# A change to a kernel

A Trainium2 kernel in Tile. Each change is traced through the code before it is run; then its result is given, and at the end why.

## The inputs

From the reference program:

~~~python
D_MODEL = 1024
BATCH = 1
SEQ = 2048
DEPTH = 1
CHUNK = 64
D_MIX = D_MODEL
D_ATT = D_MIX // 2
N_ATT_HEADS = 8
ATT_HEAD_DIM = D_ATT // N_ATT_HEADS
LEFT_CHUNKS = 8
BAND = (LEFT_CHUNKS + 1) * CHUNK
REL_CLIP = 128
D_GLA_V = D_MIX - D_ATT
N_GLA_HEADS = 4
D_GLA_K = D_GLA_V // 2
GLA_HEAD_K = D_GLA_K // N_GLA_HEADS
GLA_HEAD_V = D_GLA_V // N_GLA_HEADS
GLA_LOW_RANK = 16
GLA_TAU = 16.0
D_PLE = 256
LN_EPS = 1e-5
RMS_EPS = 1e-6
DEEPNORM_ALPHA = (2.0 * DEPTH) ** 0.25
DEEPNORM_BETA = (8.0 * DEPTH) ** -0.25
D_IN_PROJ = 4 * D_ATT + 2 * D_GLA_K + 2 * D_GLA_V + GLA_LOW_RANK
kernel_name = "hymba_chunked_attn_gla_deepnorm"
_first_inputs = setup_inputs
_narrow_inputs = setup_inputs
~~~

The reference program's inputs, by name, type and shape:

~~~text
x: float32 [1, 2048, 1024]
p: float32 [1, 1, 2048, 256]
ln_in_g: float32 [1024]
ln_in_b: float32 [1024]
w_in: float32 [1, 1024, 3600]
w_gla_gate: float32 [1, 16, 256]
b_gla_gate: float32 [1, 256]
rel_bias: float32 [1, 8, 257]
gla_norm_g: float32 [1, 4, 128]
w_out: float32 [1, 1024, 1024]
w_ple: float32 [1, 256, 1024]
w_ple_gate: float32 [1, 1024, 1024]
b_ple_gate: float32 [1, 1024]
ln_g: float32 [1, 1024]
ln_b: float32 [1, 1024]
~~~

## The kernel

This version passes the check below. Parts that the changes do not touch are left out, as marked.

~~~python
import heapq
from contextlib import ExitStack
import numpy as np
import concourse.bacc as bacc
import concourse.bass as bass
import concourse.tile as tile
from concourse import mybir
from concourse._compat import with_exitstack
from concourse.bass_utils import run_bass_kernel_spmd
import concourse._compat as _compat
def _quiet(msg, *args, **kwargs):
    kwargs.pop("level", None)
_compat.warn_once_per_call_stack = _quiet
_compat.log.warn_once_per_call_stack = _quiet
try:
    bass.log.warn_once_per_call_stack = _quiet
except Exception:
    pass
F32 = mybir.dt.float32
F32R = mybir.dt.float32r
I32 = mybir.dt.int32
AF = mybir.ActivationFunctionType
OP = mybir.AluOpType
AX = mybir.AxisListType
NEG = -1e30
ALPHA = 2.0 ** 0.25
NU = 61
DELAY = 1
LN_EPS = 1e-5
RMS_EPS = 1e-6
TAU_INV = 1.0 / 16.0
QSCALE = 0.125
@with_exitstack
def hymba_layer_kernel(
    ctx: ExitStack,
    tc: tile.TileContext,
    x: bass.AP,
    p: bass.AP,
    wi: bass.AP,
    wv: bass.AP,
    wo: bass.AP,
    wpg: bass.AP,
    wple: bass.AP,
    vec: bass.AP,
    lnrow: bass.AP,
    relr: bass.AP,
    wgate: bass.AP,
    out: bass.AP,
):
    nc = tc.nc
    seq = x.shape[0]
    NSB = seq // 1024
    base = ctx.enter_context(tc.tile_pool(name="base", bufs=1))
    pool_w = ctx.enter_context(tc.tile_pool(name="pool_w", bufs=8))
    pool_r = ctx.enter_context(tc.tile_pool(name="pool_r", bufs=2))
    pool_u = ctx.enter_context(tc.tile_pool(name="pool_u", bufs=NU))
    pool_p = ctx.enter_context(tc.tile_pool(name="pool_p", bufs=5))
    pool_t = ctx.enter_context(tc.tile_pool(name="pool_t", bufs=4))
    small = ctx.enter_context(tc.tile_pool(name="small", bufs=4))
    dram = ctx.enter_context(tc.tile_pool(name="dram", bufs=1, space=bass.MemoryType.DRAM))
    pproj = ctx.enter_context(tc.tile_pool(name="pproj", bufs=2, space=bass.MemoryType.PSUM))
    ptp = ctx.enter_context(tc.tile_pool(name="ptp", bufs=1, space=bass.MemoryType.PSUM))
    def U(name, dt=F32):
        return pool_u.tile([128, 512], dt, name=name, tag="u")
    clock = {"t": 0, "n": 0}
    pend = []
    lazy = []
    sides = []
    def defer(n, fn, heap=pend):
        clock["n"] += 1
        heapq.heappush(heap, (clock["t"] + n, clock["n"], fn))
    def run_pend(limit, heap=pend):
        while heap and heap[0][0] <= limit:
            heapq.heappop(heap)[2]()
    def step(sd):
        try:
            w = next(sd["gen"])
            sd["due"] += (1 if w is None else w) * sd["scale"]
            sd["done"] += 1
            if sd["done"] == sd["limit"]:
                sd["over"] = True
        except StopIteration:
            sd["over"] = True
    def tick():
        clock["t"] += 1
        run_pend(clock["t"])
        run_pend(clock["t"], lazy)
        for sd in list(sides):
            while not sd["over"] and sd["due"] <= clock["t"]:
                step(sd)
    def set_side(gen, scale=1.0, delay=0.0, limit=None, carry=False):
        sides.append({"gen": gen, "scale": scale, "due": clock["t"] + 1 + delay, "done": 0,
                      "limit": limit, "over": False, "carry": carry})
    def end_sides(every=False):
        for sd in list(sides):
            while not sd["over"] and (every or not sd["carry"]):
                step(sd)
        sides[:] = [sd for sd in sides if not sd["over"]]
    def end_pend():
        run_pend(1 << 60)
    hT_hi = [[None, None] for _ in range(8)]
    hT_lo = [[None, None] for _ in range(8)]
    mix = [[None, None] for _ in range(8)]
    ident = base.tile([128, 128], F32, name="ident")
    anti = base.tile([128, 128], F32, name="anti")
    jp = U("jp", I32)[:, 0:128]
    nc.gpsimd.iota(jp, pattern=[[1, 128]], base=0, channel_multiplier=-1)
    nc.gpsimd.tensor_scalar(ident, jp, 0.0, None, op0=OP.is_equal)
    nc.vector.tensor_scalar(anti, jp, 0.0, None, op0=OP.is_lt)
    nc.vector.memset(anti[64:128, 0:64], 0.0)
    vecs = base.tile([128, 30], F32, name="vecs")
    nc.sync.dma_start(vecs, vec)
    lng, lnb = vecs[:, 0:8], vecs[:, 8:16]
    gnorm, bgate = vecs[:, 24:28], vecs[:, 28:30]
    hbpg = base.tile([128, 8], F32, name="hbpg")
    nc.vector.tensor_scalar(hbpg, vecs[:, 16:24], 0.5, None, op0=OP.mult)
    nhalf = base.tile([128, 8], F32, name="nhalf")
    nc.vector.memset(nhalf, -0.5)
    state = [[base.tile([128, 128], F32, name=f"st{s}_{i}") for i in range(2)] for s in range(2)]
    for s in range(2):
        nc.vector.memset(state[s][0], 0.0)
    wgt = base.tile([128, 256], F32R, name="wgt")
    def copy_split(src, hi, lo, lo_eng):
        nc.vector.tensor_copy(hi, src)
        lo_eng.tensor_tensor(lo, src, hi.bitcast(F32), op=OP.subtract)
    def rstd_of(var, eps, n):
        v1 = small.tile([128, 4], F32, name="v1")
        nc.vector.tensor_scalar(v1[:, :n], var, eps, None, op0=OP.add)
        r = small.tile([128, 4], F32, name="rstd")
        nc.gpsimd.tensor_tensor(r[:, :n], v1[:, :n], nhalf[:, :n], op=OP.pow)
        return r
    def x_load(sb, g, blocks=range(4)):
        xs = []
        for b in blocks:
            t0 = sb * 1024 + g * 512 + b * 128
            xs.append([U("x"), U("x")])
            for hf in range(2):
                nc.sync.dma_start(xs[-1][hf], x[t0:t0 + 128, hf * 512:(hf + 1) * 512])
        return xs
    def pair_stat(sts):
        mv = small.tile([128, 2, 2], F32, name="bmv2")
        for b, st in enumerate(sts):
            nc.vector.bn_aggr(mv[:, b, :], st)
        return mv, rstd_of(mv[:, :len(sts), 1], LN_EPS, len(sts))
    def pair_nm(mv, r, n=2):
        nm = small.tile([128, 2], F32, name="nmr2")
        nc.vector.scalar_tensor_tensor(nm[:, :n], mv[:, :n, 0], -1.0, r[:, :n], op0=OP.mult, op1=OP.mult)
        return nm
    def x_stat(xs, blocks):
        sts = []
        for b in blocks:
            st = small.tile([128, 2, 6], F32, name="bst")
            for i, h in enumerate(xs[b]):
                nc.vector.bn_stats(st[:, i, :], h)
            sts.append(st)
            yield
        mr = pair_stat(sts)
        yield
        nm = pair_nm(*mr, len(sts))
        yield mr[1], nm
    def x_half(t, r, nm, b, eng):
        if eng is nc.scalar:
            nc.scalar.activation(t, t, AF.Identity, bias=nm[:, b:b + 1], scale=r[:, b:b + 1])
        else:
            eng.tensor_scalar(t, t, r[:, b:b + 1], nm[:, b:b + 1], op0=OP.mult, op1=OP.add)
    def x_norm(xs, on_act=False):
        for b in range(4):
            st = small.tile([128, 2, 6], F32, name="bst")
            for i, h in enumerate(xs[b]):
                nc.vector.bn_stats(st[:, i, :], h)
            mv = small.tile([128, 2], F32, name="bmv")
            nc.vector.bn_aggr(mv, st)
            r = rstd_of(mv[:, 1:2], LN_EPS, 1)
            yield
            if on_act:
                nm = small.tile([128, 1], F32, name="nmr")
                nc.vector.scalar_tensor_tensor(nm, mv[:, 0:1], -1.0, r[:, 0:1], op0=OP.mult, op1=OP.mult)
# ... lines 178 to 204 left out
    def w_cols(i):
        return order[i].shape[1] * order[i].shape[2]
    def w_tile(pool, dt, i, name, tag="w"):
        return pool.tile([128, 1088], dt, name=name, tag=tag)[:, 0:w_cols(i)].rearrange(
            "p (k c) -> p k c", c=order[i].shape[2])
    def w_flat(t):
        return t.rearrange("p k c -> p (k c)").bitcast(F32)
    def first_use(i):
        return keys.index(keys[i]) == i
    def w_load(i, pool=pool_r, tag="r"):
        if i >= len(order) or i in wt or not first_use(i):
            return
        if pool is pool_t:
            t = pool_t.tile([128, 6, 256], F32, name="wraw", tag="t").rearrange("p a b -> p (a b)")
            wt[i] = t[:, 0:w_cols(i)].rearrange("p (k c) -> p k c", c=order[i].shape[2])
        else:
            wt[i] = w_tile(pool, F32, i, "wraw", tag)
        queued.append(nc.sync.dma_start(wt[i], order[i]).ins)
    def w_fetch(i):
        wt[i] = w_tile(pool_w, F32R, i, "whi"), w_tile(pool_w, F32R, i, "wlo")
        for n in range(2):
            nc.sync.dma_start(w_flat(wt[i][n]), kept[keys[i]][n])
    def w_keep(i):
        if keys.count(keys[i]) > 1:
            kept[keys[i]] = d = dram.tile([2, 128, w_cols(i)], F32, name="wkept%d" % i)
            for n in range(2):
                nc.sync.dma_start(d[n], w_flat(wt[i][n]))
    def w_split(i, part=None):
# ... lines 233 to 236 left out
        if not isinstance(wt[i], tuple):
# ... lines 238 to 241 left out
            else:
                nc.scalar.activation(hi, raw, AF.Copy)
            wt[i] = (raw, hi, None)
        if part in (None, "lo"):
# ... lines 246 to 250 left out
    def w_next(i):
        def rest():
            w_split(i)
            w_load(i + 2)
        w_split(i, "act")
        defer(2, rest, lazy)
    def w_done(i):
        del wt[i]
        defer(DELAY, lambda: w_next(i + 4), lazy)
    def gemm(i, ks, c0, rhs, evac, last, cols=slice(0, 512), ps=None, lo_last=False):
        w_split(i)
        hi, lo = wt[i]
        if ps is None:
            ps = pproj.tile([128, 512], F32, name="proj")
# ... lines 265 to 279 left out
    def h_rhs(g):
        return lambda k: (hT_hi[k][g], hT_lo[k][g])
    AQ, AK, AV, AG, GQ, GK, GV, GG = 0, 4, 8, 12, 16, 18, 20, 24
# ... lines 283 to 285 left out
    I = lambda *ns: [("i", n) for n in ns]
# ... lines 287 to 300 left out
    def take(n):
        c = cur[0]
        cur[0] += n
        return list(range(c, c + n))
    def load_rows():
        rows = []
        for i in range(2):
            for hf in range(2):
                t = pool_p.tile([128, 640], F32, name="rows", tag="p")
                nc.sync.dma_start(t[:, 0:512], bass.AP(
                    tensor=lnrow.tensor, offset=lnrow.offset + i * 1024 + hf * 512,
                    ap=[[0, 128], [1, 512]]))
                rows.append(t[:, 0:512])
        return rows
    def ln_store(sb, g, b, hf, y, rows, eng, mul=None):
        (mul or nc.vector).tensor_tensor(y, y, rows[hf], op=OP.mult)
        eng.tensor_tensor(y, y, rows[2 + hf], op=OP.add)
        ln_put(sb, g, b, hf, y)
    def ln_put(sb, g, b, hf, y):
        t0 = sb * 1024 + g * 512 + b * 128
        nc.sync.dma_start(out[t0:t0 + 128, hf * 512:(hf + 1) * 512], y)
    def ln_out(sb, g, rows, ys, pst):
        for b in range(4):
            st = small.tile([128, 2, 6], F32, name="bst")
# ... lines 325 to 333 left out
            mv = small.tile([128, 2], F32, name="bmv")
            nc.vector.bn_aggr(mv, st)
            nm = small.tile([128, 1], F32, name="nmu")
# ... lines 337 to 343 left out
            for hf in range(2):
                nc.vector.scalar_tensor_tensor(y[hf], y[hf], r[:, 0:1], rows[hf],
                                               op0=OP.mult, op1=OP.mult)
                nc.vector.tensor_tensor(y[hf], y[hf], rows[2 + hf], op=OP.add)
                ln_put(sb, g, b, hf, y[hf])
            yield
    def ln_last(sb, g, rows, ys, pst):
        st = [small.tile([128, 8, 6], F32, name="bst8") for _ in range(4)]
        y = [[U("ysb"), U("ysb")] for _ in range(4)]
        pss = {}
        def part(b, ks, ps):
            c = lambda k: slice(k % 4 * 128, k % 4 * 128 + 128)
            for k in ks:
                nc.tensor.transpose(ps[:, c(k)], ys[k][:, b * 128:(b + 1) * 128], ident)
            for k in ks:
                nc.vector.bn_stats(st[b][:, k, :], ps[:, c(k)])
        sc = {}
        def scale(b0):
            mv, r = pair_stat(st[b0:b0 + 2])
            nm = pair_nm(mv, r)
            for b in range(2):
                sc[b0 + b] = mv[:, b, 0:1], r[:, b:b + 1], nm[:, b:b + 1]
        def norm(b, hf):
            src = pss[b] if hf else y[b][0]
            nc.scalar.activation(y[b][hf], src, AF.Identity, bias=sc[b][2], scale=sc[b][1])
        def fin(b, hf):
            norm(b, hf)
            ln_store(sb, g, b, hf, y[b][hf], rows, nc.vector)
        for b in range(4):
            ps = pst(0)
            part(b, range(4), ps)
            nc.scalar.activation(y[b][0], ps, AF.Copy)
            yield 2.4
        for b in range(2):
# ... lines 378 to 395 left out
        yield 100
        TT = lambda eng, b, hf, i, op: eng.tensor_tensor(y[b][hf], y[b][hf], rows[2 * i + hf], op=op)
        for k in (6, 7):
            for b in range(2, 4):
                part(b, [k], pss[b])
        mv, r = pair_stat(st[2:])
        for b in range(2):
            nc.vector.scalar_tensor_tensor(y[2 + b][1], pss[2 + b], mv[:, b, 0:1], rows[1],
                                           op0=OP.subtract, op1=OP.mult)
        nm = pair_nm(mv, r)
        for b in range(2):
            nc.scalar.activation(y[2 + b][0], y[2 + b][0], AF.Identity, bias=nm[:, b:b + 1], scale=r[:, b:b + 1])
        for b in range(2):
            nc.vector.scalar_tensor_tensor(y[2 + b][1], y[2 + b][1], r[:, b:b + 1], rows[3],
                                           op0=OP.mult, op1=OP.add)
            ln_put(sb, g, 2 + b, 1, y[2 + b][1])
        for b in range(2, 4):
            TT(nc.vector, b, 0, 0, OP.mult)
            TT(nc.vector, b, 0, 1, OP.add)
            ln_put(sb, g, b, 0, y[b][0])
    def silu_evac(ps, k, g, first):
        t = U("t")
        nc.scalar.activation(t, ps, AF.Tanh, scale=0.5)
        if first:
            mix[k][g] = U("mix")
            nc.vector.scalar_tensor_tensor(mix[k][g], t, 1.0, ps, op0=OP.add, op1=OP.mult)
        else:
            nc.vector.scalar_tensor_tensor(t, t, 1.0, ps, op0=OP.add, op1=OP.mult)
            nc.vector.scalar_tensor_tensor(mix[k][g], t, 0.5, mix[k][g], op0=OP.mult, op1=OP.mult)
    Fd = dram.tile([8, 64, 768], F32, name="relrows")
    khist = dram.tile([4, 2, 128, 512], F32, name="khist")
    pled = dram.tile([8, 128, 512], F32, name="pled")
    vhist = dram.tile([2, 4, 2, 128, 512], F32, name="vhist")
    def rel_load():
        ext = pool_t.tile([128, 6, 256], F32, name="ext", tag="t").rearrange("p a b -> p (a b)")[0:8, 0:768]
        nc.sync.dma_start(ext[:, 511:767], relr[:, 0:256])
        return ext
    def rel_rows(ext):
        nc.vector.memset(ext[:, 767:768], 0.0)
        nc.vector.tensor_copy(ext[:, 0:511], ext[:, 511:512].to_broadcast([8, 511]))
        nc.scalar.dma_start(Fd, ext[:, None, :].to_broadcast([8, 64, 768]))
    def gla_phase(sb):
        es = ExitStack()
        gps = es.enter_context(tc.tile_pool(name="glaps", bufs=1, space=bass.MemoryType.PSUM))
        glrT = [U("glrT", F32R), U("glrT", F32R)]
        for t in glrT:
            nc.gpsimd.memset(t.bitcast(F32), 0.0)
        att = []
        ps_tp = lambda: ptp.tile([128, 512], F32, name="tp")
        ps_kv = lambda: gps.tile([128, 512], F32, name="kvp")
        ins = {}
        def ev_q(u):
            def ev(ps):
                ins[u, "q"] = U("gq")
                nc.scalar.activation(ins[u, "q"], ps, AF.Copy, scale=QSCALE)
            return ev
        def ev_k(u):
            def ev(ps):
                ins[u, "k"] = U("gk")
                nc.scalar.activation(ins[u, "k"], ps, AF.Copy)
            return ev
        def gemm_v(i, u, b0, lo_last=False, last=False):
            g = u % 2
            w_split(i)
            w_split(i + 1)
            nw = max(256, order[i].shape[2])
            W = [wt[i + n] if nw > 256 else [t.rearrange("p (k a) c -> p k (a c)", a=2) for t in wt[i + n]]
                 for n in range(2)]
            if b0 == 0:
                ins[u, "v"] = [U("gv").rearrange("p (b c) -> p b c", c=256) for _ in range(2)]
                if nw > 256:
                    ins[u, "g"] = U("glr")
            j = 0
            for b in (b0, b0 + 1):
                if nw > 256 or b == b0:
                    ps = pproj.tile([128, 512], F32, name="proj")
                c0 = 0 if nw > 256 else b % 2 * 256
                job = [[(k, hT_hi, 0), (k, hT_lo, 0), (k, hT_hi, 1)] for k in range(8)]
                if lo_last:
                    job = [x[:2] for x in job] + [x[2:] for x in job]
                job = sum(job, [])
                for n, (k, h, m) in enumerate(job):
                    nc.tensor.matmul(ps[:, c0:c0 + nw], lhsT=h[k][g][:, b * 128:(b + 1) * 128],
                                     rhs=W[k // 4][m][:, k % 4, :], start=(n == 0), stop=(n == 23))
                    j += 1
                    if j % 8 == 0:
                        tick()
                if nw > 256:
                    defer(1, lambda ps=ps, b=b: ev_vg(ps, u, b))
            if last:
                w_done(i)
                w_done(i + 1)
            if nw == 256:
                v = ins[u, "v"][b0 // 2].rearrange("p b c -> p (b c)")
                defer(1, lambda: nc.scalar.activation(v, ps, AF.Copy))
        def ev_vg(ps, u, b):
            v, gl = ins[u, "v"][b // 2][:, b % 2, :], ins[u, "g"]
            nc.scalar.activation(v, ps[:, 0:256], AF.Copy)
            nc.scalar.activation(gl[:, b * 16:b * 16 + 16], ps[:, 256:272], AF.Copy)
            if b == 3:
                defer(3, lambda: ev_g(u % 2, gl))
        def ev_g(g, gl):
            p2 = ps_tp()
            for b in range(4):
                nc.tensor.transpose(p2[0:16, b * 128:(b + 1) * 128], gl[:, b * 16:b * 16 + 16], ident)
            hl = glrT[g]
            nc.scalar.activation(hl[0:16, :], p2[0:16, :], AF.Copy)
            nc.scalar.activation(hl[64:80, :], p2[0:16, :], AF.Copy)
            nc.vector.tensor_tensor(hl[32:48, :], p2[0:16, :], hl[0:16, :].bitcast(F32), op=OP.subtract)
        half = [slice(0, 64), slice(64, 128)]
        gated = {}
        def gates(s, g):
            eL, en, L, kd = (U(n) for n in ("eL", "en", "L", "kd"))
            z = ps_tp()
            nc.tensor.matmul(z, lhsT=wgt[:, s * 128:(s + 1) * 128], rhs=glrT[g], start=True, stop=True)
            bg = bgate[:, s:s + 1]
            yield 1
            nc.scalar.activation(eL, z, AF.Abs, bias=bg)
            nc.scalar.activation(eL, eL, AF.Exp, scale=-1.0)
            nc.vector.tensor_scalar(en, z, bg, 0.0, op0=OP.add, op1=OP.min)
            yield 2
            nc.scalar.activation(eL, eL, AF.Ln, bias=1.0)
            yield 2.2
            nc.vector.tensor_tensor(en, en, eL, op=OP.subtract)
            nc.vector.tensor_tensor_scan(L, mask, en, 0.0, OP.mult, OP.add)
            yield 1.5
            nc.scalar.activation(eL, L, AF.Exp, scale=TAU_INV)
            nc.scalar.activation(en, L, AF.Exp, scale=-TAU_INV)
            Le = c42(L)[:, :, :, 63]
            W = small.tile([128, 4, 2], F32, name="W")
            nc.vector.tensor_tensor(W[:, :, 0], Le[:, :, 0], Le[:, :, 1], op=OP.add)
            nc.vector.tensor_copy(W[:, :, 1], Le[:, :, 1])
            dA = small.tile([128, 4, 2], F32, name="dA")
            yield 1.2
            kn = pool_t.tile([128, 6, 256], F32, name="kn", tag="t").rearrange(
                "p a b -> p (a b)")[:, 0:768].rearrange("p (b a t) -> p b a t", b=4, a=3)
            nc.vector.tensor_tensor(c42(kd), W[:, :, :, None].to_broadcast([128, 4, 2, 64]), c42(L),
                                    op=OP.subtract)
            nc.vector.tensor_tensor(kn[:, :, 1, :], Le[:, :, 0:1].to_broadcast([128, 4, 64]),
                                    c42(L)[:, :, 0, :], op=OP.subtract)
            nc.scalar.activation(dA[:, :, 0], W[:, :, 0], AF.Exp, scale=TAU_INV)
            nc.scalar.activation(dA[:, :, 1], Le[:, :, 0], AF.Exp, scale=TAU_INV)
            yield 1.5
            nc.scalar.activation(kd, kd, AF.Exp, scale=TAU_INV)
            nc.scalar.activation(kn[:, :, 1, :], kn[:, :, 1, :], AF.Exp, scale=TAU_INV)
            gated[s, g] = eL, en, kd, kn, dA
        def c42(t):
            return t.rearrange("p (b c t) -> p b c t", c=2, t=64)
        def unit(s, g, before):
            yield from before
            u = 2 * s + g
            q, k = ins.pop((u, "q")), ins.pop((u, "k"))
            v = ins.pop((u, "v"))
            eL, en, kd, kn, dA = gated.pop((s, g))
            qf, kf, qp, qn = (U(n) for n in ("qf", "kf", "qp", "qn"))
            nc.vector.tensor_tensor(kd, kd, k, op=OP.mult)
            nc.vector.tensor_tensor(qf, q, eL, op=OP.mult)
            yield 2
            nc.vector.tensor_tensor(kn[:, :, 0:3:2, :], c42(k), c42(en), op=OP.mult)
            nc.vector.tensor_tensor(kn[:, :, 1, :], kn[:, :, 1, :], c42(k)[:, :, 0, :], op=OP.mult)
            p2 = ps_kv()
            for b in range(4):
                nc.tensor.transpose(p2[:, b * 128:(b + 1) * 128], kd[:, b * 128:(b + 1) * 128], ident)
            kdT = U("kdT")
            nc.scalar.activation(kdT, p2, AF.Copy)
            yield 1.5
            nc.vector.tensor_tensor(qn, q, en, op=OP.mult)
            nc.vector.tensor_tensor(kf, k, eL, op=OP.mult)
            yield 1
            kv = ps_kv()
            for b in range(4):
                for h, r in enumerate(half):
                    nc.tensor.matmul(kv[r, b * 128:(b + 1) * 128],
                                     lhsT=kdT[:, b * 128 + 64 * h:b * 128 + 64 * h + 64],
                                     rhs=v[b // 2][:, b % 2, h * 128:(h + 1) * 128], start=True, stop=True)
            kvs = U("kvs")
            nc.scalar.activation(kvs, kv, AF.Copy)
            sts = fixed("sts").rearrange("p (b d) -> p b d", d=128)
            st = [state[s][g], sts[:, 0, :], sts[:, 1, :], sts[:, 2, :], state[s][1 - g]]
            nc.vector.tensor_copy(c42(qp)[:, :, 0, :], c42(qf)[:, :, 0, :])
            nc.vector.tensor_tensor(c42(qp)[:, :, 1, :], c42(qf)[:, :, 1, :],
                                    dA[:, :, 1:2].to_broadcast([128, 4, 64]), op=OP.mult)
            for b in range(4):
                nc.vector.scalar_tensor_tensor(st[b + 1], st[b], dA[:, b, 0:1], kvs[:, b * 128:(b + 1) * 128],
                                               op0=OP.mult, op1=OP.add)
            yield 2
            C = [gps.tile([128, 4, 128], F32, name=f"CN{h}") for h in range(2)]
            N = [gps.tile([128, 4, 128], F32, name=f"O{h}")[:, :, 0:64] for h in range(2)]
            for b in range(4):
                t0 = b * 128
                for c, o, t in ((0, 0, 0), (2, 1, 1), (1, 0, 1)):
                    for h, r in enumerate(half):
                        nc.tensor.matmul(C[h][half[o], b, t * 64:t * 64 + 64], lhsT=kn[r, b, c, :],
                                         rhs=qf[r, t0 + t * 64:t0 + t * 64 + 64], start=True, stop=True)
                for o in range(2):
                    t1 = slice(t0 + o * 64, t0 + o * 64 + 64)
                    for h, r in enumerate(half):
                        nc.tensor.matmul(N[h][half[o], b, :], lhsT=kf[r, t1], rhs=qn[r, t1],
                                         start=True, stop=True)
            for h in range(2):
                nc.scalar.activation(att[h][half[0]], C[h][half[0]], AF.Copy)
                nc.scalar.activation(att[h][half[1], :, 64:128], C[h][half[1], :, 64:128], AF.Copy)
            for h in range(2):
                for o, r in enumerate(half):
                    c = slice(64 * o, 64 * o + 64)
                    nc.vector.copy_predicated(att[h][r, :, c],
                                              anti.bitcast(I32)[r, None, c].to_broadcast([64, 4, 64]),
                                              N[h][r])
            yield 4
            O = [gps.tile([128, 4, 128], F32, name=f"O{h}") for h in range(2)]
            for b in range(4):
                for h, r in enumerate(half):
                    nc.tensor.matmul(O[h][:, b, :], lhsT=qp[r, b * 128:(b + 1) * 128], rhs=st[b][r, :],
                                     start=(b == 0), stop=False, skip_group_check=True)
            for b in range(4):
                for h in range(2):
                    nc.tensor.matmul(O[h][:, b, :], lhsT=att[h][:, b, :],
                                     rhs=v[b // 2][:, b % 2, h * 128:(h + 1) * 128],
                                     start=False, stop=True, skip_group_check=True)
            yield 1
            set_side(tail(s, g, O), carry=True)
        def tail(s, g, O):
            sq = [U(f"sq{h}").rearrange("p (b d) -> p b d", b=4) for h in range(2)]
            for h in range(2):
                nc.scalar.activation(sq[h], O[h], AF.Square)
            yield 2
            rs = []
            for h in range(2):
                ss = small.tile([128, 4], F32, name="ss")
                nc.vector.tensor_reduce(ss, sq[h], axis=AX.X, op=OP.add)
                nc.vector.tensor_scalar(ss, ss, 1.0 / 128.0, None, op0=OP.mult)
                rs.append(rstd_of(ss, RMS_EPS, 4))
            yield 4
            for h in range(2):
                nc.vector.tensor_tensor(sq[h], O[h], rs[h][:, :, None].to_broadcast([128, 4, 128]),
                                        op=OP.mult)
            yield 3
            for h in range(2):
                p2 = gps.tile([128, 4, 128], F32, name=f"O{h}").rearrange("p a b -> p (a b)")
                for b in range(4):
                    nc.tensor.transpose(p2[:, b * 128:(b + 1) * 128], sq[h][:, b, :], ident)
                mix[4 + 2 * s + h][g] = U("mix")
                nc.scalar.activation(mix[4 + 2 * s + h][g], p2, AF.Copy,
                                     scale=gnorm[:, 2 * s + h:2 * s + h + 1])
                yield 2
        a = take(4)
        b4 = take(4)
        gg = take(2)
        def four(idx, s, g):
            u = 2 * s + g
            for b0 in (0, 2):
                gemm_v(idx[0], u, b0, last=(g == 1 and b0 == 2))
            gemm(idx[2], 8, 0, h_rhs(g), ev_q(u), g == 1)
            gemm(idx[3], 8, 0, h_rhs(g), ev_k(u), g == 1)
        def head(idx):
            names = ("O0", "O1", "tp")
            n = [0]
            def bank():
                n[0] += 1
                m = names[n[0] % 3]
                return ps_tp() if m == "tp" else gps.tile([128, 4, 128], F32, name=m).rearrange(
                    "p a b -> p (a b)")
            pss = [gps.tile([128, 4, 128], F32, name=f"CN{i}").rearrange("p a b -> p (a b)")
                    for i in range(2)]
            lo, hi = slice(0, 256), slice(256, 512)
            E = mybir.EngineType
            xs = edge["x0"]
            def side():
                yield from ln_T(0, xs, bank, range(2, 4))
                for b0 in (0, 2):
                    for v in x_stat(edge["x"], (b0, b0 + 1)):
                        pass
                    yield
                    for b in range(2):
                        for hf in range(2):
                            x_half(edge["x"][b0 + b][hf], *v, b, nc.scalar)
                    yield
                wgr = gate.pop()
                for r in (0, 32, 64):
                    r = slice(r, r + 16)
                    nc.vector.tensor_copy(wgt[r, :], wgr[r, :])
                nc.vector.tensor_tensor(wgt[r, :], wgr[r, :], wgt[r, :].bitcast(F32), op=OP.subtract)
                rel_rows(edge.pop("ext"))
                for _ in ln_T(1, edge["x"], bank):
                    yield 2
            F = edge["f"]
            V = idx[:2]
            pT = {}
            def p_T():
                for k in range(2):
                    ps = bank()
                    for b in range(4):
                        nc.tensor.transpose(ps[:, b * 128:(b + 1) * 128],
                                            edge["p0"][b // 2][:, b % 2 * 256 + k * 128:b % 2 * 256 + k * 128 + 128],
                                            ident)
                    pT[k] = U("pTh", F32R), U("pTl", F32R)
                    nc.scalar.activation(pT[k][0], ps, AF.Copy)
                    nc.vector.tensor_tensor(pT[k][1], ps, pT[k][0].bitcast(F32), op=OP.subtract)
            def ev_f(s):
                def ev(ps):
                    t = U("ple")
                    nc.scalar.activation(t, ps, AF.Copy)
                    nc.sync.dma_start(pled[s], t)
                return ev
            def first():
                st = [x_stat(xs, (b,)) for b in range(2)]
                for _ in range(2):
                    next(st[0])
                yield
                next(st[1])
                r, nm = next(st[0])
                next(st[1])
                x_half(xs[0][0], r, nm, 0, nc.scalar)
                x_half(xs[0][1], r, nm, 0, nc.vector)
                yield
                r, nm = next(st[1])
                x_half(xs[1][0], r, nm, 0, nc.scalar)
                x_half(xs[1][1], r, nm, 0, nc.vector)
                yield
                w_split(F[1], "lo")
                w_load(idx[3])
                edge["x"] = x_load(0, 1)
                w_split(V[0], "act")
                yield
                for k, _ in enumerate(ln_T(0, xs, bank, range(0, 2))):
                    if k == 1:
                        w_split(V[1], "act")
                    if k == 4:
                        w_split(V[0], "lo")
                    yield
            with tc.manual_schedule(engines={E.DVE, E.Activation, E.Pool}):
                w_split(F[0], "dve")
                p_T()
                w_split(F[0], "lo")
                w_load(idx[2])
                w_split(F[1], "act")
                set_side(first(), delay=-1)
                for s in range(8):
                    gemm(F[s // 4], 2, 2 * (s % 4), lambda k: pT[k], ev_f(s), False, lo_last=True)
                end_sides()
                end_pend()
                for f in F:
                    del wt[f]
                w_split(V[1], "lo")
                w_split(idx[2], "act")
                st = [x_stat(xs, (b,)) for b in (2, 3)]
                for _ in range(2):
                    next(st[0])
                next(st[1])
                v2 = next(st[0])
# ... lines 746 to 766 left out
        def ps_any():
            turn[0] += 1
            return gps.tile([128, 4, 128], F32, name=("CN0", "CN1", "O0", "O1")[turn[0] % 4]).rearrange(
                "p a b -> p (a b)")
# ... lines 771 to 775 left out
        fixed = lambda name, dt=F32: pool_p.tile([128, 640], dt, name=name, tag="p")[:, 0:512]
        mask = fixed("smask")
        nc.gpsimd.memset(mask, 1.0)
        nc.gpsimd.memset(mask.rearrange("p (c t) -> p c t", t=64)[:, :, 0:1], 0.0)
        for h in range(2):
            t = fixed(f"att{h}")
            nc.gpsimd.memset(t, 0.0)
            att.append(t.rearrange("p (b t) -> p b t", b=4))
# ... lines 784 to 800 left out
        def close():
            end_sides(True)
            es.close()
        edge["close"] = close
    def attn_phase(sb):
        es = ExitStack()
        aps = None
        Q = {}
        K = {}
        V = {}
        def ev_q(pr, g):
            def ev(ps):
                qh = [U("qh", F32R), U("qh", F32R)]
                ql = [U("ql", F32R), U("ql", F32R)]
                for h in range(2):
                    r = slice(64 * h, 64 * h + 64)
                    for d in (h, 1 - h):
                        o = slice(64 * d, 64 * d + 64)
                        nc.scalar.activation(qh[h][o, :], ps[r, :], AF.Copy, scale=QSCALE)
                    for d in (h, 1 - h):
                        o = slice(64 * d, 64 * d + 64)
# ... lines 822 to 826 left out
        def ev_k(pr, g):
            def ev(ps):
                for h in range(2):
                    K[pr, g, h] = t = U("k", F32R)
                    r = slice(64 * h, 64 * h + 64)
                    o = slice(64 - 64 * h, 128 - 64 * h)
                    nc.scalar.activation(t[r, :], ps[r, :], AF.Copy)
                    nc.vector.tensor_tensor(t[o, :], ps[r, :], t[r, :].bitcast(F32), op=OP.subtract)
                    if g == 1 and sb + 1 < NSB:
                        nc.sync.dma_start(khist[pr, h], t.bitcast(F32))
            return ev
        def gemm_v(i, pr, g, last):
            w_split(i)
            w_split(i + 1)
            W = [[t.rearrange("p (k a) c -> p k (a c)", a=2) for t in wt[i + n]] for n in range(2)]
            for bp in range(2):
                ps = pproj.tile([128, 512], F32, name="proj")
# ... lines 844 to 856 left out
        def ev_v(ps, pr, g, bp):
            p4 = ps.rearrange("p (b e c) -> p b e c", b=2, e=2)
            for e in range(2):
                if bp == 0:
                    V[pr + e, g] = U("v")
                t = V[pr + e, g]
                nc.scalar.activation(t.rearrange("p (b c) -> p b c", c=128)[:, 2 * bp:2 * bp + 2, :],
                                     p4[:, :, e], AF.Copy)
                if bp and (e or g and sb + 1 < NSB):
                    nc.sync.dma_start(vhist[sb % 2, pr + e, g], t)
        def v_load(pr, g):
            V[pr, g] = t = U("v")
            nc.sync.dma_start(t, vhist[(sb if g >= 0 else sb - 1) % 2, pr, g % 2])
        def hist(pr, h):
            if sb == 0:
                return
            K[pr, -1, h] = t = U("k", F32R)
            nc.sync.dma_start(t.bitcast(F32), khist[pr, h])
            if h == 0:
                v_load(pr, -1)
        bias = {}
        def load_bias(pr, h):
            f = Fd[:]
            bias[pr, h] = t = pool_p.tile([128, 640], F32, name="bias", tag="p")
            nc.gpsimd.memset(t[64:128, 0:64], NEG)
            nc.gpsimd.memset(t[0:64, 576:640], NEG)
            with tc.issue_after(queued[-1]):
                for r0 in (0, 64):
                    nc.sync.dma_start(t[r0:r0 + 64, r0:r0 + 576], bass.AP(
                        tensor=f.tensor, offset=f.offset + (2 * pr + h) * 64 * 768 + 127,
                        ap=[[767, 64], [1, 576]]))
        steps = [(pr, g, h, qp, a) for pr in range(4) for g in range(2) for qp in range(2)
                 for h in range(2) for a in range(2)]
        st = {}
# ... lines 891 to 893 left out
        def blk(n):
            pr, g, h, qp, a = steps[n]
            i = sb * 8 + g * 4 + 2 * qp + a
            return i, min(i, 4) + 1
        def S(n):
            pr, g, h, qp, a = steps[n]
            qh, ql = Q[pr, g]
            i, nkb = blk(n)
            j = 2 * qp + a
            ncol = nkb * 128
            ps = aps.tile([128, 1024], F32, name="S")
# ... lines 905 to 918 left out
            P = pool_p.tile([128, 640], F32, name="P", tag="p")
            s4 = small.tile([128, 4], F32, name="s4")
            nc.vector.tensor_tensor_reduce(P[:, :ncol], ps[:, 512 - n_prev:512 + n_cur],
                                           bias[pr, h][:, 640 - ncol:640], 1.0, -3e38,
                                           OP.add, OP.max, s4[:, 0:1])
            nc.vector.tensor_scalar(s4[:, 1:2], s4[:, 0:1], -1.0, None, op0=OP.mult)
            nc.scalar.activation(P[:, :ncol], P[:, :ncol], AF.Exp, bias=s4[:, 1:2], scale=1.0,
                                 accum_out=s4[:, 2:3])
            st[n] = (P, s4)
        def norm(n):
            ncol = blk(n)[1] * 128
            P, s4 = st[n]
            nc.vector.reciprocal(s4[:, 3:4], s4[:, 2:3])
            nc.gpsimd.tensor_scalar(P[:, :ncol], P[:, :ncol], s4[:, 3:4], 1.0,
                                    op0=OP.mult, op1=OP.mult)
        def T(n):
            a = steps[n][4]
            i, nkb = blk(n)
            P, _ = st.pop(n)
            if a == 0:
                pts[n // 2] = pool_t.tile([128, 6, 256], F32, name="PT", tag="t")
# ... lines 940 to 943 left out
            for b0 in range(0, nkb, 3):
                nb = min(3, nkb - b0)
                ps = aps.tile([128, 3, 128], F32, name="PT", bufs=2)
# ... lines 947 to 951 left out
                else:
                    nc.scalar.activation(pt[:, ks, cs], ps[:, :nb, :], AF.Copy)
        def PV(n):
            pr, g, _, qp, _ = steps[n]
            i, _ = blk(n - 1)
            pt = pts.pop(n // 2 - 1), pts.pop(n // 2)
            if qp == 0:
                pvs[pr, g] = aps.tile([128, 512], F32, name="PV")
# ... lines 960 to 962 left out
            for m, b in enumerate(ks):
# ... lines 964 to 966 left out
                for h in range(2):
                    r = slice(64 * h, 64 * h + 64)
                    nc.tensor.matmul(pv[r, qp * 256 + c0:qp * 256 + c1],
                                     lhsT=V[pr, gi][:, kb * 128 + 64 * h:kb * 128 + 64 * h + 64],
                                     rhs=pt[h][:, b - k0, c0:c1], start=(m == 0), stop=(m == len(ks) - 1))
            if qp == 1:
                nc.vector.scalar_tensor_tensor(mix[pr][g], pvs.pop((pr, g)), 0.5, mix[pr][g],
                                               op0=OP.mult, op1=OP.mult)
        def attn():
            N = len(steps)
            for n in range(N + 4):
                if 0 <= n - 1 < N:
                    norm(n - 1)
                if n < N:
                    pr, g, h, qp, a = steps[n]
                    if pr % 2 and n % 8 == 0:
                        v_load(pr, g)
                    if g == 1 and qp == 1 and a == 1 and pr < 3:
                        S(n)
                        load_bias(pr + 1, h)
# ... lines 987 to 996 left out
        def gate(i, pr, g):
            gemm(i, 8, 0, h_rhs(g), lambda ps: silu_evac(ps, pr, g, True), g == 1)
        for pr in range(4):
            odd = pr % 2
            idx = take(4)
            for g in range(2):
# ... lines 1003 to 1022 left out
                if aps is None:
                    edge.pop("close")()
                    aps = es.enter_context(tc.tile_pool(name="attnps", bufs=1, space=bass.MemoryType.PSUM))
# ... lines 1026 to 1038 left out
    def mix_split(g):
        for k in (4, 5, 0, 1, 2, 3, 6, 7):
            mh[k][g] = U("mh", F32R)
            if g == 1 and k < 4:
                ml[k][g] = pool_p.tile([128, 640], F32R, name="mlp", tag="p")[:, 0:512]
            else:
                ml[k][g] = U("ml", F32R)
            nc.scalar.activation(mh[k][g], mix[k][g], AF.Copy)
            nc.vector.tensor_tensor(ml[k][g], mix[k][g], mh[k][g].bitcast(F32), op=OP.subtract)
            yield
    edge = {}
    def out_phase(sb):
        es = ExitStack()
        ops = es.enter_context(tc.tile_pool(name="outps", bufs=1, space=bass.MemoryType.PSUM))
        ps_tq = lambda: ops.tile([128, 512], F32, name="tq", bufs=3)
# ... lines 1054 to 1056 left out
        def p_T(g):
            big = lambda name, dt: pool_t.tile([128, 6, 256], dt, name=name, tag="t")
# ... lines 1059 to 1065 left out
            for k in range(2):
# ... lines 1067 to 1070 left out
                c = slice(k * 512, (k + 1) * 512)
                nc.scalar.activation(h_[:, c], ps, AF.Copy)
                nc.vector.tensor_tensor(l_[:, c], ps, h_[:, c].bitcast(F32), op=OP.subtract)
                pT[k] = (h_[:, c], l_[:, c])
                yield
        def ev_r(s, g):
            def ev(ps):
                t = U("t")
                nc.vector.scalar_tensor_tensor(t, hT_hi[s][g].bitcast(F32), ALPHA, ps,
                                               op0=OP.mult, op1=OP.add)
                nc.vector.scalar_tensor_tensor(t, hT_lo[s][g].bitcast(F32), ALPHA, t,
                                               op0=OP.mult, op1=OP.add)
                nc.scalar.activation(hT_hi[s][g], t, AF.Copy)
                nc.vector.tensor_tensor(hT_lo[s][g], t, hT_hi[s][g].bitcast(F32), op=OP.subtract)
            return ev
        def ev_ple(s):
            def ev(ps):
                ple[s] = U("ple")
                nc.scalar.activation(ple[s], ps, AF.Copy)
            return ev
        def r_sum(s, g):
            y = ys[g][s] = U("y")
            nc.gpsimd.tensor_tensor(y, hT_hi[s][g].bitcast(F32), hT_lo[s][g].bitcast(F32), op=OP.add)
        def ev_y(s, g, cols=slice(0, 512)):
            def ev(ps):
                t = U("t")[:, cols]
                nc.scalar.activation(t, ps[:, cols], AF.Tanh, scale=0.5, bias=hbpg[:, s:s + 1])
                nc.vector.scalar_tensor_tensor(t, t, 1.0, ple[s][:, cols], op0=OP.add, op1=OP.mult)
                if ys[g][s] is not None:
                    y = ys[g][s][:, cols]
                    nc.vector.scalar_tensor_tensor(y, t, 0.5, y, op0=OP.mult, op1=OP.add)
                    return
                y = ys[g][s] = U("y")
                nc.vector.scalar_tensor_tensor(y, t, 0.5, hT_hi[s][g].bitcast(F32),
                                               op0=OP.mult, op1=OP.add)
                nc.vector.tensor_tensor(y, y, hT_lo[s][g].bitcast(F32), op=OP.add)
            return ev
        wos = take(8)
# ... lines 1109 to 1125 left out
        for g in range(2):
# ... lines 1127 to 1131 left out
                def side():
                    yield from p_T(1)
                    if nxt:
                        yield from x_norm(xs, True)
                set_side(side(), scale=3)
            else:
                rows = load_rows()
                def side():
                    if nxt:
                        yield from ln_T(0, xs, ps_tq)
                        edge["x"] = x_load(sb + 1, 1)
                    yield from ln_out(sb, 0, rows, ys[0], ps_tq)
                    if nxt:
                        yield from x_norm(edge["x"], True)
                set_side(side(), scale=1.0 if nxt else 1.1)
                if not nxt:
                    bank = lambda n: ptp.tile([128, 512], F32, name="tp") if n else ps_tq()
# ... lines 1149 to 1156 left out
            def half(hf, s):
                c = slice(hf * 256, hf * 256 + 256)
                gemm(idx[s], 8, 0, h_rhs(g), ev_y(s, g, c), hf == 1, c)
            E = mybir.EngineType
# ... lines 1161 to 1190 left out
            def side(ps_tp=ps_any):
                yield from ln_T(1, edge["x"], ps_tp)
                yield from ln_out(*edge["out"], ps_tp)
# ... lines 1194 to 1198 left out
_INS = ["x", "p", "wi", "wv", "wo", "wpg", "wple", "vec", "lnrow", "relr", "wgate"]
# ... lines 1200 to 1202 left out
    def slabs(w):
        k, n = w.shape
        return c(w.reshape(k // 128, 128, n // 128, 128).transpose(2, 1, 0, 3))
# ... lines 1206 to 1226 left out
def build(ins, body):
    nc = bacc.Bacc("TRN2", target_bir_lowering=False, num_devices=1)
    args = [nc.dram_tensor(f"in_{n}_dram", ins[n].shape, mybir.dt.from_np(ins[n].dtype),
                           kind="ExternalInput").ap() for n in _INS]
    seq = ins["x"].shape[0]
    o = nc.dram_tensor("out_0_dram", (seq, 1024), F32, kind="ExternalOutput").ap()
    with tile.TileContext(nc) as tc:
        body(tc, *args, o)
    nc.finalize()
    return nc
def kernel(**inputs):
    ins = _layout(inputs)
    nc = build(ins, hymba_layer_kernel)
    r = run_bass_kernel_spmd(nc, [{f"in_{n}_dram": ins[n] for n in _INS}], core_ids=[0])
    return r.results[0]["out_0_dram"].reshape(1, -1, 1024)
~~~

## The check

Each version is built for the chip and then run in the instruction-level simulator with its race detector on. The run must end, and the outputs must be finite and agree with the reference within bounds. A version can fail by a data race, a semaphore race, a deadlock, NaN or inf, wrong values, a read of memory that it has not written, or a refusal by the build. The simulator fills memory that was never written with NaN and refuses most reads of bytes that still belong to an earlier tile. Tile gives a tile its slot at its first write; tiles of one tag take their slots in the order in which the code first writes them, while other ready work may be reordered; a deadlock over slots is found when the kernel is built.

## Change 1, to the kernel above

~~~diff
--- before.py
+++ after.py
@@ -24,7 +24,7 @@
 AX = mybir.AxisListType
 NEG = -1e30
 ALPHA = 2.0 ** 0.25
-NU = 61
+NU = 57
 DELAY = 1
 LN_EPS = 1e-5
 RMS_EPS = 1e-6
~~~

### Trace

1. The diff has one hunk: `NU = 61` becomes `NU = 57`. `NU` is the `bufs` of `pool_u`, whose tiles all carry tag "u" and are `[128, 512]` of 4 bytes, so 2048 bytes per partition each. Four slots go. No PSUM bank, shape or written semaphore changes.

2. Space: the pool shrinks by 4 × 2048 = 8192 bytes per partition. No refusal for lack of space can come from that.

3. Slot rule: a U tile takes its slot at its first write, in code order, and gives it back after its last accessor. Fewer slots only delay a writer if the reader that frees the slot stands earlier in the code. If every slot's last reader depends on the blocked first write, or on work behind it, the wait never ends. The first question is whether more than 57 tiles are live at any code point.

4. Long-lived tiles: `hT_hi` and `hT_lo` are `[[None, None] for _ in range(8)]` each, so 2 × 16 = 32. Their filling is in `ln_T`, which is left out. Their use is printed: `ev_r` reads `hT_hi[s][g]` and `hT_lo[s][g]` for the residual and rewrites them in place, and `ev_y` or `r_sum` reads them again. All 32 therefore last from the projections into `out_phase`.

5. `mix` holds 8 × 2 tiles. `tail` writes `mix[4 + 2 * s + h][g]`, 8 tiles. `silu_evac` with `first` writes `mix[pr][g]`, 8 more. `mix_split` reads all of them. At the end of attention this gives 32 + 16 = 48.

6. Attention, pr = 3, g = 1, late steps. `ev_q` makes two `qh` and two `ql`: 4. `ev_k` makes one per h; `K[3,0]` and `K[3,1]` make 4. V has `V[3,0]` and `V[3,1]`: 2. Block 6 has `min(i, 4) + 1` = 5 key blocks, 2 to 6, so the g = 0 tiles are still needed. Sum: 48 + 4 + 4 + 2 = 58. The one term open to doubt is `mix[3][1]`: if its gate came after the last `S`, the sum would be 57. The phase's gemm order is left out, so this place alone shows a count at or one above the limit.

7. The first trips are lighter. At pr = 0, g = 0 of sb = 0 there are 32 `hT`, 8 GLA `mix`, 4 Q, 2 K and 2 V, or 48. The middle trip pr = 1, g = 1 has 32 + 8 + 4 + 4 + 4 + 2 = 54. Neither exceeds 57 by itself.

8. Output projection. `mix_split(g)` writes `mh[k][g] = U("mh", F32R)` and `ml[k][g]`. For g = 0 that is 16 U tiles. For g = 1 it is 8 `mh` and 4 `ml`, since `g == 1 and k < 4` moves four to `pool_p`. The split tiles come to 28 in U.

9. Are both g halves live together? `wos = take(8)` takes one set of eight weights for the phase, and the loop over them is left out. If each `wos` weight serves g = 0 and g = 1 in turn, all 28 remain until the last weight: 32 + 28 = 60, and `t = U("t")` in `ev_r` makes 61. That is exactly the old `NU`, and it explains why four `ml` tiles were moved to `pool_p`. The unseen loop keeps this from being a full proof.

10. Even with only g = 0 split, the count is high. Before any g = 0 split operand is released, there are 32 `hT`, 16 g = 0 split tiles and 8 unsplit g = 1 `mix` tiles, or 56. During the last trip `mix[7][0]` is still live while its `mh` and `ml` are written: 32 + 8 + 14 + 1 + 2 = 57. The pool is full, and one further live temporary exceeds it. The first g = 1 trip, before a g = 0 tile is freed, needs 56 + 2 = 58.

11. Could a shortage appear as corruption instead? Tile makes the first write wait on the release of the slot, so no live tile is overwritten. The failure form is a cycle: the new tile waits for a release, and the release waits for a reader placed later on an engine whose order `manual_schedule` fixes, or depending on the new tile. The build finds it.

12. Weighing: space and races close. Counts of 58 in late attention and 61 in the output projection stand against 57 slots, and the tiles holding the slots have their readers later in the code. The attention peak is met first if the gate precedes the last scores; otherwise the output projection is. The forecast is a slot deadlock at build.

Verdict before the run: it deadlocks (chance of passing: 4 in 100).

### Result

The version deadlocked.

~~~text
DeadlockException: Deadlock detected!
Tile whi_5242 (needed by I-5243, InstActivation from kernel.py::243) is waiting for a slot of tag 'w' of pool 'pool_w' (bufs=8); all of that tag's slots are held by whi_4582, whi_4716, whi_5019, whi_5111, wlo_4602, wlo_4740, wlo_5049, wlo_5129.
Tile wraw_5257 (needed by I-5258, InstDMACopy from kernel.py::222) is waiting for a slot of tag 'r' of pool 'pool_r' (bufs=2); all of that tag's slots are held by wraw_5054, wraw_5134.
Tile ml_5114 (needed by I-5116, InstTensorTensor from kernel.py::1047) is waiting for a slot of tag 'u' of pool 'pool_u' (bufs=57); all of that tag's slots are held by hh_268, hh_287, hh_308, hh_327, hh_346, hh_362, hh_371, hh_380, hh_666, hh_696, hh_723, hh_744, hh_759, hh_786, hh_807, hh_826, hl_269, hl_288, hl_309, hl_328, hl_347, hl_363, hl_372, hl_381, hl_667, hl_697, hl_724, hl_745, hl_760, hl_787, hl_808, hl_827, mh_4938, mh_4956, mh_4976, mh_5006, mh_5023, mh_5041, mh_5056, mh_5073, mh_5113, mix_1619, mix_1664, mix_2173, mix_2205, mix_2832, mix_3338, mix_4203, mix_4709, ml_4939, ml_495 [cut]
If the tiles on a line above must be live at the same time, raise bufs= for their tag or give some of them another tag.
  line 1239, in kernel: nc = build(ins, hymba_layer_kernel)
  line 1233, in build: with tile.TileContext(nc) as tc:
~~~

## Why change 1 failed

Another version passed the same check. Against the failing version (the hunks that bear on the fault; 4 others are left out):

~~~diff
--- before.py
+++ after.py
@@ -24,7 +24,7 @@
 AX = mybir.AxisListType
 NEG = -1e30
 ALPHA = 2.0 ** 0.25
-NU = 57
+NU = 61
 DELAY = 1
 LN_EPS = 1e-5
 RMS_EPS = 1e-6
~~~

The last `pool_u` wait is for `ml_5114`, written by `nc.vector.tensor_tensor(ml[k][g], mix[k][g], mh[k][g].bitcast(F32), op=OP.subtract)` in `mix_split`. The printed part of the holder list counts 32 `hh`/`hl` tiles, 9 `mh` and 8 `mix`, together 49. The remaining 8 of the 57, cut after `ml_4939` and one more, are likely the g = 0 `ml` tiles. The ninth `mh`, `mh_5113`, is the first of g = 1. So the group's first trip, k = 4, needs 32 + 16 + 8 + 2 = 58.

The g = 0 split tiles were still held when the g = 1 split began. The same weights probably serve both halves, and the `w` slots (four `whi`, four `wlo`) and the two `r` slots are full as well, so `whi_5242` and `wraw_5257` wait too, probably behind this. That link between the waits is likely; the output loop is left out.

Carried on by hand, the g = 1 trips peak at 61 on k = 7, provided no g = 0 tile goes: 32 + 16 + 8 + 4 + 1. The deciding rule comes from the message: a tile waits while all slots of its tag are held. `NU = 61` supplies exactly that peak, so it cures the shortage. The `mix_split` lines stand in the passing kernel too and were protected by those four slots.

On a chip. The build stops while the instructions are being ordered, so no program exists and nothing reaches a chip.

The trace in hindsight. Step 10 decided it: "The first g = 1 trip, before a g = 0 tile is freed, needs 56 + 2 = 58" is the wait for `ml_5114`. Step 9's 60 plus one recounts to 61; it rested on the left-out `wos` loop. The printed holders, with eight `mh` of g = 0 among them, support its premise that the g = 0 tiles stay.

Step 12 ranks "Counts of 58 in late attention" as possibly met first. Step 6's 58 leaned on a left-out gate order, and no `qh`, `ql`, `k` or `v` tile is among the printed holders. The stall is in the output split, so 57 slots sufficed for the attention phase that came before it; a later attention phase was not reached. Either way the passing version's 61 covers 58.

To carry over. When a change lowers the `bufs` of a shared tag, count the live tiles at every phase's peak, above all where split copies of a second half are made while the first half's are still unread, and compare each peak with the new number.
